# A change to a kernel

A Trainium2 kernel in Tile. Each change is traced through the code before it is run; then its result is given, and at the end why.

## The inputs

From the reference program:

~~~python
D_MODEL = 2048
BATCH = 1
SEQ = 512
DEPTH = 1
DEC_BATCH = 8
DEC_SEQ = 4
PAST_LEN = 2048
PAGE_SIZE = 128
HEAD_DIM = 64
D_CONV = D_MODEL // 2
N_HEADS = (D_MODEL // 2) // HEAD_DIM
D_ATTN = N_HEADS * HEAD_DIM
D_MIX = D_CONV + D_ATTN
CONV_A_WIDTH = 31
DIL_PATTERNS = ((128, 1), (512, 4), (2048, 16))
WIN_MAX = max(w for w, _ in DIL_PATTERNS)
ROPE_THETA = 10000.0
D_FF = 5632
FFN_CONV_WIDTH = 3
EPS = 1e-6
NEG_INF = -1e30
kernel_name = 'hymba_conformer_dilated_convffn_step'
_drawn_inputs = setup_inputs
def setup_inputs(seed: int = 0) -> dict:
    key = jax.random.key(seed)
    ks = jax.random.split(key, 26)
    def nrm(k, shape, s):
        return jax.random.normal(k, shape, jnp.float32) * s
    wb = min(WIN_MAX, PAST_LEN)
    L = DEPTH
    return {
        'x_prompt': nrm(ks[0], (BATCH, SEQ, D_MODEL), 1.0),
        'x_sample': nrm(ks[1], (DEC_BATCH, DEC_SEQ, D_MODEL), 1.0),
        'cache_win_k': nrm(ks[2], (L, DEC_BATCH, wb, N_HEADS, HEAD_DIM), 1.0),
        'cache_win_v': nrm(ks[3], (L, DEC_BATCH, wb, N_HEADS, HEAD_DIM), 1.0),
        'state_conv_a': nrm(ks[4], (L, DEC_BATCH, CONV_A_WIDTH - 1, D_CONV), 0.5),
        'state_ffn_conv': nrm(ks[5], (L, DEC_BATCH, FFN_CONV_WIDTH - 1, 2 * D_FF), 0.5),
        'c_prompt': nrm(ks[6], (BATCH, D_MODEL), 1.0),
        'c_sample': nrm(ks[7], (DEC_BATCH, D_MODEL), 1.0),
        'norm_mix_g': 1.0 + nrm(ks[8], (L, D_MODEL), 0.02),
        'norm_ffn_g': 1.0 + nrm(ks[9], (L, D_MODEL), 0.02),
        'w_ada': nrm(ks[10], (L, D_MODEL, 6 * D_MODEL), 0.5 * D_MODEL ** -0.5),
        'b_ada': nrm(ks[11], (L, 6 * D_MODEL), 0.02),
        'w_in': nrm(ks[12], (L, D_MODEL, 2 * D_CONV + 3 * D_ATTN), D_MODEL ** -0.5),
        'conv_a_w': nrm(ks[13], (L, CONV_A_WIDTH, D_CONV), CONV_A_WIDTH ** -0.5),
        'conv_a_b': nrm(ks[14], (L, D_CONV), 0.02),
        'ln_a_g': 1.0 + nrm(ks[15], (L, D_CONV), 0.02),
        'ln_a_b': nrm(ks[16], (L, D_CONV), 0.02),
        'q_norm_g': 1.0 + nrm(ks[17], (L, HEAD_DIM), 0.02),
        'k_norm_g': 1.0 + nrm(ks[18], (L, HEAD_DIM), 0.02),
        'w_out': nrm(ks[19], (L, D_MIX, D_MODEL), D_MIX ** -0.5),
        'w_up': nrm(ks[20], (L, D_MODEL, 2 * D_FF), D_MODEL ** -0.5),
        'ffn_conv_w': nrm(ks[21], (L, FFN_CONV_WIDTH, 2 * D_FF), FFN_CONV_WIDTH ** -0.5),
        'ffn_conv_b': nrm(ks[22], (L, 2 * D_FF), 0.02),
        'w_down': nrm(ks[23], (L, D_FF, D_MODEL), D_FF ** -0.5),
    }
def setup_inputs(seed=0):
    import zlib
    import numpy as np
    out = dict(_drawn_inputs(seed))
    spreads = {}
    factors = {'norm_mix_g': 2.77,
     'norm_ffn_g': 2.921,
     'conv_a_b': 8.0,
     'ln_a_g': 8.0,
     'ln_a_b': 8.0,
     'q_norm_g': 8.0,
     'k_norm_g': 2.839,
     'ffn_conv_b': 8.0}
    for name, (base, spread) in spreads.items():
        noise = np.random.default_rng([zlib.crc32(name.encode()), seed]).standard_normal(out[name].shape)
        drawn = base * np.exp(spread * noise) if base else spread * noise
        out[name] = __import__('jax').numpy.asarray(drawn.astype(out[name].dtype))
    for name, factor in factors.items():
        out[name] = (out[name] * factor).astype(out[name].dtype)
    return out
~~~

## The kernel

This version passes the check below. Parts that the changes do not touch are left out, as marked.

~~~python
from collections import deque
from contextlib import ExitStack
from functools import partial
from itertools import chain
import numpy as np
import concourse.bass as bass
import concourse.tile as tile
from concourse import mybir
F32 = mybir.dt.float32
F32R = mybir.dt.float32r
AF = mybir.ActivationFunctionType
ALU = mybir.AluOpType
AX = mybir.AxisListType
PSUM = bass.MemoryType.PSUM
P = 128
D = 2048
KT = D // P
SEQ = 512
DB = 8
DT = 4
HALF = 272
HP = 256
HS = 16
N_HEADS = 16
HD = 64
NP = N_HEADS // 2
DC = 1024
CT = DC // P
W_CONV = 31
D_FF = 5632
FT = D_FF // P
UT = 2 * FT
PAST = 2048
EPS = 1e-6
NEG = -1e30
PATTERNS = ((128, 1), (512, 4), (2048, 16))
NOLD = 896
NKEY = NOLD + DB * DT
USEG = 2 + SEQ
UW = USEG + DB * (2 + DT)
UN = UW - 2
CHUNK = 4
NCHUNK = FT // CHUNK
RAW_W = 3
RAW_S = 4
W_BUFS = 5
T_BUFS = 4
QKR = 4
XB = 1
RATE = 2.4
FRATE = 4
TAPS = 3
SIDE2 = 4
PLAN = "h1 a2 h2 a3 h3 a4 h4 a5 h5 a6 a7 h6 m s q7 n v7"
RAW_G = 4
Q = 8
YM = 3
PLAIN = 3
NFIRST = 8
FIRST = ((0, 1), (1, 1), (2, 2), (4, 2), (6, 2), (8, 2), (10, 2), (12, 2), (14, 2))
ADA_STAGES = ([(k, 16 + k, n) for k, n in FIRST] + [(32, 36, 4), (40, 44, 4)] +
              [(48 + k, 64 + k, 4) for k in (0, 4, 8, 12)] + [(80, 84, 4), (88, 92, 4)])
VISITS = ([(f % CHUNK, f + 1 - min(f + 1, CHUNK), min(f + 1, CHUNK), 0 if f == CHUNK else None)
# ... lines 64 to 67 left out
OFF_IDENT, OFF_ONES, OFF_BLK = 0, 128, 256
OFF_HMASK = 384
C_SMALL = 392
C_ROPE = 2 * 2 * HALF
C_PM = 4 * P
C_SM = NKEY
def sample_positions():
    pos = np.arange(PAST)
    keep = (pos >= PAST - 512) | (pos % 16 < DT)
    return pos[keep]
def log_mult(delta):
    m = np.zeros(delta.shape, np.int64)
    for window, dil in PATTERNS:
        m += (delta >= 0) & (delta <= window) & (delta % dil == 0)
    return np.where(m > 0, 8.0 * np.log(np.maximum(m, 1)), NEG).astype(np.float32)
def token_positions():
    s = np.tile(PAST + np.arange(DT), DB // 2)
    return np.concatenate([np.arange(256), s, np.arange(256, 512), s])
def constants():
# ... lines 87 to 96 left out
    rope = np.concatenate([np.tile(cos, (4, 1)), np.tile(np.concatenate([-sin, sin]), (2, 1))], axis=1)
# ... lines 98 to 106 left out
def build(ctx, tc, A):
    nc = tc.nc
    def pool(name, bufs=1, space=None, side=None, to=ctx):
        kw = {"name": name, "bufs": bufs}
        if space is not None:
            kw["space"] = space
        if side is not None:
            kw["side"] = side
        return to.enter_context(tc.tile_pool(**kw))
# ... lines 116 to 123 left out
    def f32(p, shape, name, **kw):
        return p.tile(shape, F32, name=name, **kw)
    def main_ps():
        return ps_main.tile([P, 2, 512], F32, name="acc")
    def halves(t):
        return t[:, :, 0:HALF]
    def pv(t):
        return t[:, :, 0:HP]
    def sv(t):
        return t[:, :, HP:HALF]
    def sv4(t):
        return t[:, :, HP:HALF].rearrange("p c (b t) -> p c b t", t=DT)
    def strided(view, dims):
        return bass.AP(view.tensor, view.offset, [list(view.ap[0])] + dims)
    def per_batch(ap):
        return ap.rearrange("p (c b o) -> p c b o", c=2, o=1).broadcast_to([P, 2, DB // 2, DT])
# ... lines 140 to 162 left out
    def raw_tile():
        return rs.tile([P, 1024], F32, name="raw_s", bufs=RAW_S)
    def load_w(src):
        raw = wp.tile([P, 1024], F32, name="raw_w", bufs=RAW_W)
        ins = nc.sync.dma_start(raw, src).ins
        return raw.rearrange("p (u a m) -> p u a m", u=2, m=P), ins
    def split_w(r3):
        hi = wp.tile([P, 4, P], F32R, name="whi", bufs=3)
        lo = wp.tile([P, 4, P], F32R, name="wlo", bufs=3)
        pace[0] = split(hi, lo, r3)
        return hi, lo
    def at(x, k):
        return [t[:, k] for t in x]
    def mm3(out, whi, wlo, xhi, xlo, start, stop):
        prods = ((whi, xhi), (whi, xlo), (wlo, xhi))
        for i, (w, x) in enumerate(prods):
            for c in range(2):
                nc.tensor.matmul(out[:, c, 0:HALF], lhsT=w, rhs=x[c],
                                 start=start and i == 0, stop=stop and i == 2)
    def mm_unit(out, src, xhi, xlo, k0, start, stop):
        raw, ins = load_w(src)
        for u in range(2):
            hi, lo = split_w(raw[:, u])
            tick(TAPS)
            for a in range(4):
                k = 4 * u + a
                mm3(out, hi[:, a, :], lo[:, a, :], at(xhi, k0 + k), at(xlo, k0 + k),
                    start and k == 0, stop and k == 7)
        return ins
    def mm_pair_unit(outs, src, xhi, xlo, k0, start, stop):
        raw, _ = load_w(src)
        for u in range(2):
            hi, lo = split_w(raw[:, u])
            for a in range(4):
                k = 2 * u + a // 2
                mm3(outs[a % 2], hi[:, a, :], lo[:, a, :], at(xhi, k0 + k), at(xlo, k0 + k),
                    start and k == 0, stop and k == 3)
    def run(*gens):
        for g in gens:
            for _ in g:
                pass
# ... lines 204 to 208 left out
    def tick(n):
        credit[0] = min(credit[0] + n, len(background))
        while credit[0] >= 1:
            credit[0] -= 1
            with tc.issue_after(pace[0]):
                background.popleft()()
    def interleave(main, side, rate):
        due = 0.0
        for n, _ in enumerate(main):
            if n % 2:
                next(pend[0], None)
            due += rate
            while due >= 1.0:
                due -= 1.0
                next(side, None)
    def ada_loads(s, get):
        n = ADA_STAGES[s][2]
        for i in range(KT * n // 4):
            t = get()
            nc.sync.dma_start(t, A[f"w_ada{s}"][i])
            yield t
    def behind(ins, rest):
        with tc.issue_after(ins):
            rest()
    def ada_stage(psp, tmp, s, loaded=None, banks=None):
# ... lines 234 to 236 left out
        ps = banks[0] if banks is not None else psp.tile([P, 512], F32, name="x", bufs=XB)
        loaded = loaded or ada_loads(s, raw_tile)
        def unit(i, t, first, last):
            for k in range(per):
                kt = per * i + k
                for j in range(groups):
                    c = w * (groups * k + j)
                    ins = nc.tensor.matmul(ps[32 * j:32 * j + 9, 0:w], lhsT=silc[:, kt, :], rhs=t[:, c:c + w],
                                           start=first and k == 0, stop=last and k == per - 1).ins
            return ins
# ... lines 247 to 257 left out
        st = tmp.tile([P, 256], F32, name="ast", bufs=1)
# ... lines 259 to 262 left out
        pt = banks[1] if banks is not None else psp.tile([P, 512], F32, name="m")
# ... lines 264 to 267 left out
        for u, t0 in enumerate((t_a, t_b)):
            nc.vector.tensor_tensor(
# ... lines 270 to 272 left out
                op=ALU.add)
    def scale_fold(base, gains, k0, n):
        m = modT[:, base + k0:base + k0 + n, :]
        nc.vector.scalar_tensor_tensor(
            m, m, 1.0, gains[:, k0:k0 + n].rearrange("p (k o) -> p k o", o=1).broadcast_to([P, n, 9]),
            op0=ALU.add, op1=ALU.mult)
    def wtile(tmp):
        return tmp.tile([P, 2, HALF], F32, name="w", bufs=W_BUFS)
    def newton(dst, r, v, tmp, add, mul):
        a = wtile(tmp)
        nc.vector.scalar_tensor_tensor(a, v, add, r, op0=ALU.add, op1=ALU.mult)
        nc.vector.scalar_tensor_tensor(a, a, mul, r, op0=ALU.mult, op1=ALU.mult)
        nc.vector.scalar_tensor_tensor(dst, a, 1.5, r, op0=ALU.add, op1=ALU.mult)
    def rstd_from(ps, n, tmp, dst):
        r = wtile(tmp)
        nc.scalar.activation(r, halves(ps), AF.Ln, bias=eps_t[:, 0:1], scale=1.0 / n)
        nc.scalar.activation(r, r, AF.Exp, scale=-0.5)
        newton(dst, r, halves(ps), tmp, n * EPS, -0.5 / n)
    def sumsq(acc, src, tmp, first):
        if first:
            nc.scalar.activation(acc, src, AF.Square)
        else:
            sq = wtile(tmp)
            nc.scalar.activation(sq, src, AF.Square)
            nc.vector.tensor_tensor(acc, acc, sq, op=ALU.add)
    def ones_sum(ps, w, src, start=True, stop=True):
        for c in range(2):
            nc.tensor.matmul(ps[:, c, 0:HALF], lhsT=w, rhs=src[:, c, :], start=start, stop=stop)
    def modulated(xk, rstd, sc, sh, hi, lo, xn):
        nc.vector.tensor_tensor(xn, xk, rstd, op=ALU.mult)
        nc.scalar.activation(pv(xn), pv(xn), AF.Identity, bias=modT[:, sh, 0:1], scale=modT[:, sc, 0:1])
        nc.vector.tensor_tensor(sv4(xn), sv4(xn), per_batch(modT[:, sc, 1:9]), op=ALU.mult)
        nc.vector.tensor_tensor(sv4(xn), sv4(xn), per_batch(modT[:, sh, 1:9]), op=ALU.add)
        if hi is None:
            return
        for c in range(2):
            split(hi[c], lo[c], xn[:, c])
    def gated_add(dst, ps, gate, tmp):
        nc.vector.scalar_tensor_tensor(pv(dst), pv(ps), modT[:, gate, 0:1], pv(dst),
                                       op0=ALU.mult, op1=ALU.add)
        t = tmp.tile([P, 2, HS], F32, name="tg", bufs=2)
        nc.vector.tensor_tensor(t.rearrange("p c (b t) -> p c b t", t=DT), sv4(ps),
                                per_batch(modT[:, gate, 1:9]), op=ALU.mult)
        nc.vector.tensor_tensor(sv(dst), sv(dst), t, op=ALU.add)
    pinned = [False]
    def pin(ins):
        return tc.keep_in_program_order(ins) if pinned[0] else ins
    def split(hi, lo, src):
        pin(nc.scalar.copy(hi, src))
        return pin(nc.vector.tensor_tensor(lo, src, hi.bitcast(F32), op=ALU.subtract)).ins
    def hl_tiles():
        return tuple(zip(*(hl_half(c) for c in range(2))))
    def hl_half(c):
        return [hlp.tile([P, KT, HALF], F32R, name=f"h{n}{c}") for n in ("hi", "lo")]
    def half_tile():
        return halfp.tile([P, 8, 2, HALF], F32, name="half")
# ... lines 329 to 344 left out
    def qkr_tile():
        return wk.tile([P, 2, HALF], F32, name="qkr", bufs=QKR)
# ... lines 347 to 358 left out
        ins = nc.scalar.activation(sq, xh[k // 8][:, k % 8], AF.Square).ins
# ... lines 360 to 362 left out
    with tc.issue_after(ins):
        nc.scalar.dma_start(rope, A["c_rope"])
        nc.scalar.dma_start(pm, A["c_pm"])
    def first_tile(t, blocks, k0, n):
        ps = main_ps()
        for a, (hi, lo) in enumerate(blocks):
            mm3(ps, hi, lo, xhi_k(k0 + a), xlo_k(k0 + a), a == 0, a == n - 1)
        if k0 == 0:
            nc.scalar.copy(part[:, t], halves(ps))
        else:
            nc.vector.tensor_tensor(part[:, t], halves(ps), part[:, t], op=ALU.add)
    def xhi_k(k):
        return at(hhi, k)
    def xlo_k(k):
        return at(hlo, k)
    def first_tiles(s, k0, n):
        for g in range(n):
            raw, _ = load_w(A[f"w_in0_{s}"][g])
            for u in range(2):
                hi, lo = split_w(raw[:, u])
                for j in range(4 // n):
                    first_tile((8 // n) * g + (4 // n) * u + j,
                               [(hi[:, n * j + a, :], lo[:, n * j + a, :]) for a in range(n)], k0, n)
                yield
    for s, (k0, n) in enumerate(FIRST):
# ... lines 388 to 397 left out
    def qk_tile(src, n, dst_new, hp):
# ... lines 399 to 406 left out
        for c in range(2):
            s_ps = psm.tile([P, 512], F32, name="m")
# ... lines 409 to 423 left out
    def attn_prompt(hp, qr, kr, vt):
        rows = [slice(HD * par, HD * par + HD) for par in range(2)]
        for qi in range(4):
            n = P * (qi + 1)
            shared = qi < 2
            def m_tile():
                return psm.tile([P, 512], F32, name="m")
            def t_tile():
                return wk.tile([P, 512], F32, name="t2k", bufs=T_BUFS)
# ... lines 433 to 444 left out
            for par, s_ps in enumerate(sps):
                p = both[:, 256 * par:256 * par + 256] if shared else t_tile()
                st = wk.tile([P, 3], F32, name="st", bufs=8)
# ... lines 448 to 479 left out
    def project(t):
        if t < 4:
            return part[:, t]
        ps = main_ps()
        mm_unit(ps, w_in[t, 0], hhi, hlo, 0, True, False)
        yield
        mm_unit(ps, w_in[t, 1], hhi, hlo, 8, False, True)
        src = wtile(wk)
        nc.scalar.copy(src, halves(ps))
        yield
        return src
    early = {}
    def q_part(hp):
        src = yield from project(3 * hp)
        early[hp] = qk_tile(src, 0, qs, hp)
    def qk_pair(hp):
        if hp not in early:
            yield from q_part(hp)
        qr = early.pop(hp)
        src = yield from project(3 * hp + 1)
        kr = qk_tile(src, 1, kn, hp)
        nc.scalar.dma_start(A["o_k_p"][hp], pv(kr))
        early[hp] = qr, kr
        heads_qk.add(hp)
    def v_part(hp):
# ... lines 505 to 508 left out
        vt = wk.tile([P, 4, P], F32, name="vt", bufs=1)
        t_ps = psm.tile([P, 512], F32, name="m")
# ... lines 511 to 517 left out
    def qkv(hp):
        return chain(qk_pair(hp), v_part(hp))
    def finish_attention():
        yield from pend[0]
    def ada_rest(stages, psp, tmp):
        for s in stages:
            yield from ada_stage(psp, tmp, s)
    def gate_tile(ps_g):
        sig = wtile(wk)
        sig_ins = nc.scalar.activation(sig, halves(ps_g), AF.Sigmoid).ins
        with tc.issue_after(sig_ins):
            nc.scalar.preload_act_table_set("natural_log_exp_and_others")
        return sig
    def conv_tile(i, ps_v, sig, g_p=None, g_s=None):
        if g_p is None:
            g_p = r2p.tile([P, 30 + SEQ], F32, name="g_p", bufs=2)
            g_s = r2p.tile([P, DB, 30 + DT], F32, name="g_s", bufs=2)
# ... lines 535 to 541 left out
        def win(j):
            return g_p[:, j:j + SEQ].rearrange("p (c n) -> p c n", c=2)
        def tap(j):
            nc.vector.scalar_tensor_tensor(pa, win(j), cw[:, i, j:j + 1], pa, op0=ALU.mult, op1=ALU.add)
        def sample(c):
            pr = wk.tile([P, 4, DT, W_CONV + 1], F32, name="t2k", bufs=T_BUFS)
            win_s = strided(g_s[:, 4 * c:4 * c + 4, :], [[30 + DT, 4], [1, DT], [1, W_CONV]])
            taps = cw[:, i, 0:W_CONV].rearrange("p (a o j) -> p a o j", a=1, o=1).broadcast_to([P, 4, DT, W_CONV])
            nc.vector.tensor_tensor(pr[:, :, :, 0:W_CONV], win_s, taps, op=ALU.mult)
            nc.vector.tensor_reduce(sv4(acc)[:, c], pr[:, :, :, 0:W_CONV], axis=AX.X, op=ALU.add)
            if c:
                nc.vector.tensor_scalar(sv(acc), sv(acc), cw[:, i, W_CONV:W_CONV + 1], None, op0=ALU.add)
                nc.scalar.dma_start(A["o_ca_s"][i], g_s)
# ... lines 555 to 558 left out
        if i:
            background.append(lambda: nc.gpsimd.tensor_tensor(asum, acc, asum if i > 1 else mixA[:, 0], op=ALU.add))
    def conv_group(i):
        sig = None
        for t in (1, 0):
            ps = main_ps()
            for h in range(2):
                mm_unit(ps, w_in[24 + 2 * i + t, h], hhi, hlo, 8 * h, h == 0, h == 1)
                if h and t:
                    sig = gate_tile(ps)
                elif h:
                    conv_tile(i, ps, sig)
                yield
    hk = NOLD // 2
    def attn_sample(j):
        while not {2 * j, 2 * j + 1} <= heads_qk:
            yield
        qb = r2p.tile([P, DB, 2, 32], F32, name="qb")
# ... lines 577 to 584 left out
        p = r2p.tile([P, NKEY], F32, name="p")
        st = wk.tile([P, 6], F32, name="sst", bufs=2)
        for h in range(2):
            w = hk + 32 * h
            s_ps = psm.tile([P, 512], F32, name="x", bufs=XB)
            for o in range(2):
                for n in range(2):
# ... lines 592 to 596 left out
                    for g in range(4):
                        nc.tensor.matmul(s_ps[32 * g:32 * g + 32, 0:hk], lhsT=qb[:, 2 * g + o, n, :],
                                         rhs=ks[g], start=o == 0 and n == 0, stop=o == 1 and n == 1,
                                         skip_group_check=True)
                    if h:
                        for g in range(4):
                            nc.tensor.matmul(s_ps[32 * g:32 * g + 32, hk:w], lhsT=qb[:, 2 * g + o, n, :],
                                             rhs=kn[:, 2 * j + n].rearrange("p c n -> p (c n)"),
                                             start=False, stop=o == 1 and n == 1, skip_group_check=True)
                yield
            nc.vector.tensor_tensor_reduce(p[:, h * hk:h * hk + w], s_ps[:, 0:w], smk[:, h * hk:h * hk + w], scale=1.0,
# ... lines 608 to 614 left out
        o_ps = psm.tile([P, 512], F32, name="x", bufs=XB)
        for kt in range(8):
            w = P if kt < 7 else 32
            if kt == 4:
                while not {2 * j, 2 * j + 1} <= heads:
                    yield
                vnew = r2p.tile([DB * DT, 1, 256], F32, name="vnew")
                t_ps = psm.tile([P, 512], F32, name="m")
                for n in range(2):
                    nc.tensor.transpose(t_ps[0:32, P * n:P * n + P], vn[:, 2 * j + n].rearrange("p c n -> p (c n)"), ident)
                nc.scalar.copy(vnew[:, 0], t_ps[0:32, 0:256])
            if kt % 4 == 0:
                t_ps = psm.tile([P, 512], F32, name="m")
                for q in range(4):
                    wq = P if kt + q < 7 else 32
                    nc.tensor.transpose(t_ps[0:wq, P * q:P * q + P], p[:, P * (kt + q):P * (kt + q) + wq], ident)
                pT = wk.tile([P, 512], F32, name="t2k", bufs=T_BUFS)
                if kt == 0:
# ... lines 633 to 644 left out
            for g in range(4):
                c0 = P * (kt % 4) + 32 * g
                nc.tensor.matmul(o_ps[32 * g:32 * g + 32, :], lhsT=pT[0:w, c0:c0 + 32], rhs=rhs[g],
                                 start=kt == 0, stop=kt == 7)
            yield
        om = wk.tile([P, 8, HD], F32, name="t2k", bufs=T_BUFS)
        nc.vector.tensor_tensor(om, o_ps.rearrange("p (h d) -> p h d", d=HD),
                                hmask.rearrange("p (h o) -> p h o", o=1).broadcast_to([P, 8, HD]), op=ALU.mult)
        od = wk.tile([P, HD], F32, name="t2k", bufs=T_BUFS)
        nc.vector.tensor_reduce(od, om.rearrange("p h d -> p d h"), axis=AX.X, op=ALU.add)
        t_ps = psm.tile([P, 512], F32, name="m")
        nc.tensor.transpose(t_ps[0:HD, 0:P], od, ident)
        src = t_ps[0:HD, 0:P].rearrange("p (c b n r t) -> p c b n r t", c=2, n=2, r=2, t=DT)
        for n in range(2):
# ... lines 659 to 674 left out
    def stages(a, b):
        return ada_rest(range(len(FIRST) + a, len(FIRST) + b), psm, wk)
# ... lines 677 to 679 left out
    def ln_mean():
        tick(len(background))
        ps = main_ps()
        ones_sum(ps, ones, asum)
        ln["mean"] = wtile(wk)
        nc.scalar.activation(ln["mean"], halves(ps), AF.Copy, scale=-1.0 / DC)
        yield
    def ln_var():
        ps = main_ps()
        for i in range(CT):
            nc.vector.tensor_tensor(mixA[:, i], mixA[:, i], ln["mean"], op=ALU.add)
            sq = wtile(wk)
            nc.scalar.activation(sq, mixA[:, i], AF.Square)
            ones_sum(ps, ones, sq, start=i == 0, stop=i == CT - 1)
        ln["rstd"] = wtile(wk)
        rstd_from(ps, DC, wk, ln["rstd"])
        yield
    def ln_apply():
        for i in range(CT):
            nc.vector.tensor_tensor(mixA[:, i], mixA[:, i], ln["rstd"], op=ALU.mult)
            ins = nc.scalar.activation(mixA[:, i], mixA[:, i], AF.Silu, bias=cw[:, i, W_CONV + 2:W_CONV + 3],
                                       scale=cw[:, i, W_CONV + 1:W_CONV + 2]).ins
        with tc.issue_after(ins):
            nc.scalar.preload_act_table_set("natural_log_exp_and_others")
        yield
# ... lines 705 to 707 left out
    mhi, mlo = hl_tiles()
    def split_mixed(k0, src):
        for i in range(0, 8, 2):
            for c in range(2):
                split(mhi[c][:, k0 + i:k0 + i + 2], mlo[c][:, k0 + i:k0 + i + 2], src[:, i:i + 2, c])
    split_mixed(0, mixA)
    x2 = [half_tile()]
    nc.scalar.dma_start(x2[0], A["xT"][:, 0:8])
    def gated(m, ps, tmp):
        gated_add(x2[m // 8][:, m % 8], ps, G1 + m, tmp)
    def first_pair(h, tmp):
        pss = [main_ps(), main_ps()]
        for q in range(2):
            mm_pair_unit(pss, A["w_out0"][2 * h + q], mhi, mlo, 8 * h + 4 * q, q == 0, q == 1)
            yield
        for j in range(2):
            gated(j, pss[j], tmp)
    def conv_half():
        yield from first_pair(0, wk)
        for m in range(2, 8):
            ps = main_ps()
            mm_unit(ps, A["w_out"][m, 0], mhi, mlo, 0, True, True)
            gated(m, ps, wk)
            yield
    side = chain(finish_attention(), side)
    interleave(conv_half(), side, SIDE2)
    run(side)
    scale_fold(SC2, g_ffn, 0, KT)
    nc.scalar.dma_start(A["o_k_n"], kn)
    nc.scalar.dma_start(A["o_v_n"], vn)
# ... lines 738 to 745 left out
    psf = pool("psf", bufs=4, space=PSUM)
    x2.append(half_tile())
    nc.scalar.dma_start(x2[1], A["xT"][:, 8:16])
    ssum2 = op.tile([P, 2, HALF], F32, name="ssum", bufs=1)
    def finished(m):
        nc.scalar.dma_start(A["o_y"][m], x2[m // 8][:, m % 8])
    def rest():
        yield from first_pair(1, op)
        for m in range(2):
            finished(m)
            sumsq(ssum2, x2[0][:, m], op, m == 0)
        for m in range(2, KT - 2):
            ps = main_ps()
            for h in range(1 if m < 8 else 0, 2):
                yield mm_unit(ps, A["w_out"][m, h], mhi, mlo, 8 * h, h == 0 or m < 8, h == 1)
            gated(m, ps, op)
            finished(m)
            sumsq(ssum2, x2[m // 8][:, m % 8], op, False)
    last_ada = len(FIRST) + 7
    raw_g = deque()
    loads = ada_loads(last_ada, lambda: og.tile([P, 1024], F32, name="raw_g", bufs=RAW_G))
    def loaded():
        while True:
            yield raw_g.popleft()
    ada = ada_stage(psf, op, last_ada, loaded(), [psf.tile([P, 512], F32, name="b") for _ in range(2)])
    for i, ins in enumerate(rest()):
        if ins is not None and i >= 2:
            if i >= 5 and i % 2:
                for _ in range(2):
                    next(ada, None)
            with tc.issue_after(ins):
                t = next(loads, None)
            if t is not None:
                raw_g.append(t)
    run(ada)
    def kept(src):
        hi = og.tile([P, 4, P], F32R, name="ghi", bufs=8)
        lo = og.tile([P, 4, P], F32R, name="glo", bufs=8)
        split(hi, lo, src)
        return hi, lo
    def mm_half(out, hi, lo, xhi, xlo, c, k0, start, stop):
        for a in range(4):
            for q, (w, x) in enumerate(((hi, xhi), (hi, xlo), (lo, xhi))):
                ins = nc.tensor.matmul(out[:, 0:HALF], lhsT=w[:, a], rhs=x[c][:, k0 + a],
                                       start=start and a == 0 and q == 0, stop=stop and a == 3 and q == 2,
                                       skip_group_check=True).ins
        return ins
    def gated_half(m, c, ps):
        dst = x2[m // 8][:, m % 8, c]
        nc.vector.scalar_tensor_tensor(dst[:, 0:HP], ps[:, 0:HP], modT[:, G1 + m, 0:1], dst[:, 0:HP],
                                       op0=ALU.mult, op1=ALU.add)
        t = op.tile([P, HS], F32, name="th", bufs=2)
        gate = modT[:, G1 + m, 1 + 4 * c:5 + 4 * c].rearrange("p (b o) -> p b o", o=1).broadcast_to([P, DB // 2, DT])
        nc.vector.tensor_tensor(t.rearrange("p (b t) -> p b t", t=DT),
                                ps[:, HP:HALF].rearrange("p (b t) -> p b t", t=DT), gate, op=ALU.mult)
        nc.vector.tensor_tensor(dst[:, HP:HALF], dst[:, HP:HALF], t, op=ALU.add)
    rstd2 = op.tile([P, 2, HALF], F32, name="rstd", bufs=1)
    def squared(m, c, first):
        sq = wtile(op)[:, c]
        nc.scalar.activation(sq, x2[m // 8][:, m % 8, c], AF.Square)
        if first:
            nc.vector.tensor_tensor(ssum2[:, c], ssum2[:, c], sq, op=ALU.add)
        return sq
    def norm_half(c, sq, ins):
        ps = bank()[:, 0:HALF]
        with tc.issue_after(ins):
            nc.tensor.matmul(ps, lhsT=ones, rhs=ssum2[:, c], start=True, stop=False)
            nc.tensor.matmul(ps, lhsT=ones, rhs=sq, start=False, stop=True)
        r, a = wtile(op)[:, c], wtile(op)[:, c]
        nc.scalar.activation(r, ps, AF.Ln, bias=eps_t[:, 0:1], scale=1.0 / D)
        nc.scalar.activation(r, r, AF.Exp, scale=-0.5)
        nc.vector.scalar_tensor_tensor(a, ps, D * EPS, r, op0=ALU.add, op1=ALU.mult)
        nc.vector.scalar_tensor_tensor(a, a, -0.5 / D, r, op0=ALU.mult, op1=ALU.mult)
        nc.vector.scalar_tensor_tensor(rstd2[:, c], a, 1.5, r, op0=ALU.add, op1=ALU.mult)
    def bank():
        return psf.tile([P, 512], F32, name="b")
    def normalized(c, h, j, n):
        x = x2[h][:, j:j + n, c]
        r = rstd2[:, c].rearrange("p (o n) -> p o n", o=1).broadcast_to([P, n, HALF])
        pin(nc.vector.tensor_tensor(x, x, r, op=ALU.mult))
        k = 8 * h + j
        xs = x[:, :, HP:HALF].rearrange("p k (b t) -> p k b t", t=DT)
        for base, alu in ((SC2, ALU.mult), (SH2, ALU.add)):
            m = modT[:, base + k:base + k + n, 1 + 4 * c:5 + 4 * c].rearrange("p k (b o) -> p k b o", o=1)
            pin(nc.vector.tensor_tensor(xs, xs, m.broadcast_to([P, n, DB // 2, DT]), op=alu))
    def shifted(c, h, j, n):
        for i in range(j, j + n):
            k = 8 * h + i
            x = x2[h][:, i, c, 0:HP]
            pin(nc.scalar.activation(x, x, AF.Identity, bias=modT[:, SH2 + k, 0:1], scale=modT[:, SC2 + k, 0:1]))
    def blocks(c, h, j, n):
        k = 8 * h + j
        split(bhi[c][:, k:k + n], blo[c][:, k:k + n], x2[h][:, j:j + n, c])
    def combine(j, n):
        b11, b12, b21, b22 = (x2[h][:, j:j + n, c] for h in range(2) for c in range(2))
        pin(nc.vector.tensor_tensor(b11, b12, b11, op=ALU.subtract))
        yield
        split(T1[0][:, j:j + n], T1[1][:, j:j + n], b11)
        yield
        pin(nc.vector.tensor_tensor(b12, b22, b12, op=ALU.subtract))
        yield
        split(T3[0][:, j:j + n], T3[1][:, j:j + n], b12)
        yield
        pin(nc.vector.tensor_tensor(b22, b22, b11, op=ALU.subtract))
        yield
        split(T2[0][:, j:j + n], T2[1][:, j:j + n], b22)
        yield
        pin(nc.vector.tensor_tensor(b21, b21, b22, op=ALU.subtract))
        yield
    copies = [(n, b, i) for n in "kv" for b in range(DB) for i in range(8)]
    def shift_cache(ins, n=1):
        for _ in range(n):
            if copies:
                name, b, i = copies.pop(0)
                with tc.issue_after(ins):
                    nc.sync.dma_start(
                        A[f"o_{name}_s"][b, i * D2D:(i + 1) * D2D].rearrange("(p f) -> p f", p=P),
                        A[f"cache_{name}"][b, DT * DC + i * D2D:DT * DC + (i + 1) * D2D].rearrange("(p f) -> p f", p=P))
    def mm1(out, whi, wlo, xhi, xlo, start, stop):
        for i, (w, x) in enumerate(((whi, xhi), (whi, xlo), (wlo, xhi))):
            nc.tensor.matmul(out[:, 0:HALF], lhsT=w, rhs=x, start=start and i == 0, stop=stop and i == 2,
                             skip_group_check=True)
    def direct(f, outs, load, step):
        for h in range(2):
            raws = [load(A["w_up"][t, h]) for t in (f, FT + f)]
            shift_cache(raws[1][1])
            for u in range(2):
                for i, (raw, _) in enumerate(raws):
                    hi, lo = split_w(raw[:, u])
                    step(h, u, i)
                    for a in range(4):
                        k = 4 * u + a
                        b1, b2 = at(bhi, 8 * h + k), at(blo, 8 * h + k)
                        for q, (w, x) in enumerate(((hi, b1), (hi, b2), (lo, b1))):
                            for c in range(2):
                                nc.tensor.matmul(outs[i][c][:, 0:HALF], lhsT=w[:, a], rhs=x[c],
                                                 start=h == 0 and k == 0 and q == 0, stop=h == 1 and k == 7 and q == 2,
                                                 skip_group_check=True)
    def halves_of(ts):
        return [[t[:, c] for c in range(2)] for t in ts]
    todo = [(c, h, j, 4) for c in range(2) for h in range(2) for j in (0, 4)]
    prep = deque()
    for n, chunk in enumerate(todo):
        prep.append((normalized, chunk))
        prep.append((shifted, chunk))
        if n:
            prep.append((blocks, todo[n - 1]))
    prep.append((blocks, todo[-1]))
    def prepare(n):
        for _ in range(min(n, len(prep))):
            step, chunk = prep.popleft()
            step(*chunk)
    def first_weights(n):
        h, u, i = n // 4, n // 2 % 2, n % 2
        if not u:
            raws[i] = load_w(A["w_up"][i * FT, h])
            if i:
                shift_cache(raws[i][1])
        return kept(raws[i][0][:, u])
    bhi, blo = [None, None], [None, None]
    keep, first, raws = [], [], [None, None]
    accs = [main_ps(), main_ps()]
    for c in range(2):
        for i, m in enumerate((KT - 2, KT - 1)):
            for h in range(2):
                raw = None
                if c == 0:
                    raw, _ = load_w(A["w_out"][m, h])
                for u in range(2):
                    n = 4 * i + 2 * h + u
                    if c == 0:
                        keep.append(kept(raw[:, u]))
                    hi, lo = keep[n]
                    ins = mm_half(accs[c][:, i], hi, lo, mhi, mlo, c, 8 * h + 4 * u, h == 0 and u == 0, h == 1 and u == 1)
                    if c and n == 1:
                        norm_half(0, sq, ins)
                        bhi[0], blo[0] = hl_half(0)
                    if c:
                        first.append(first_weights(n))
            gated_half(m, c, accs[c][:, i])
            sq = squared(m, c, i == 0)
            if c:
                finished(m)
    accs = [main_ps(), main_ps()]
    outs = [[[accs[c][:, i] for c in range(2)] for i in range(2)]]
    pinned[0] = True
    prepare(4)
    for c in range(2):
        for h in range(2):
            for u in range(2):
                for i in range(2):
                    n = 4 * h + 2 * u + i
                    hi, lo = first[n]
                    if i == 0:
                        prepare(3)
                    ins = mm_half(accs[c][:, i], hi, lo, bhi, blo, c, 8 * h + 4 * u, h == 0 and u == 0, h == 1 and u == 1)
                    if c == 0 and n == 0:
                        norm_half(1, sq, ins)
                        bhi[1], blo[1] = hl_half(1)
    hs.close()
    o2.close()
    o1.close()
    fs = ctx.enter_context(ExitStack())
    hf = pool("hf", to=fs)
    def operand(name):
        return [hf.tile([P, Q, HALF], F32R, name=name + n) for n in ("hi", "lo")]
    T1, T2, T3 = operand("t1"), operand("t2"), operand("t3")
    B11, B21, B22, T4 = ([t[c][:, k:k + 8] for t in (bhi, blo)] for c, k in ((0, 0), (0, 8), (1, 8), (1, 0)))
    fe = pool("fe", to=fs)
    fw = f32(fe, [P, UT, 4], "fw")
    nc.scalar.dma_start(fw, A["ffn_conv"])
    nraw = [0]
    def load_u(src):
        nraw[0] += 1
        if nraw[0] % 5 in (2, 4):
            raw = fe.tile([P, 1024], F32, name="raw_x", bufs=2)
            ins = nc.sync.dma_start(raw, src).ins
            return raw.rearrange("p (u a m) -> p u a m", u=2, m=P), ins
        return load_w(src)
    us = [f32(fe, [P, UW], n, bufs=1) for n in ("usg", "usv")]
    fp = None
    for t in us:
        nc.gpsimd.memset(t[:, 0:2], 0.0)
    def segments(t):
        return t[:, USEG:].rearrange("p (b w) -> p b w", w=2 + DT)
    def open_us(st_in, j):
        for i, t in enumerate(us):
            nc.scalar.copy(segments(t)[:, :, 0:2], st_in[:, 2 * j + i])
    def place(us, c, op, ps, t=None):
        prompt = us[:, 2 + HP * c:2 + HP * (c + 1)]
        sample = us[:, USEG:].rearrange("p (c b w) -> p c b w", c=2, w=2 + DT)[:, c, :, 2:]
        op(prompt, ps[:, 0:HP], t and t[:, 0:HP])
        op(sample, ps[:, HP:HALF].rearrange("p (b t) -> p b t", t=DT),
           t and t[:, HP:HALF].rearrange("p (b t) -> p b t", t=DT))
    def plus(out, ps, t):
        nc.vector.tensor_tensor(out, ps, t, op=ALU.add)
    def copied(out, ps, t):
        nc.scalar.copy(out, ps)
    def state_tile(c):
        st_in = fe.tile([P, 2 * CHUNK, DB, 2], F32, name="st_in", bufs=2)
        nc.scalar.dma_start(st_in, A["state_f"][c])
        return st_in
    def placed(outs, st_in, j):
        open_us(st_in, j)
        for t, out in zip(us, outs):
            for c in range(2):
                place(t, c, copied, out[c])
    def product(out, w, b, start, stop):
        for u in range(2):
            hi, lo = split_w(w[:, u])
            for a in range(4):
                k = 4 * u + a
                mm1(out, hi[:, a], lo[:, a], b[0][:, k], b[1][:, k], start and k == 0, stop and k == 7)
    def part_tile(name, bufs=1):
        return fe.tile([P, HALF], F32, name=name, bufs=bufs)
    def up_weights(f):
        g0, _ = load_u(A["w_up"][f, 0])
        v0, _ = load_u(A["w_up"][FT + f, 0])
        v1, ins = load_u(A["w_up"][FT + f, 1])
        shift_cache(ins)
        s1 = fe.tile([P, 1024], F32, name="sum", bufs=1).rearrange("p (u a m) -> p u a m", u=2, m=P)
        nc.vector.tensor_tensor(s1, v0, v1, op=ALU.add)
        nc.vector.tensor_tensor(v0, g0, v0, op=ALU.subtract)
        return g0, v0, v1, s1
    def up_mm(f, b1, b2, b3):
        a11, s3, a22, s1 = weights.pop(f)
        usg, usv = us
        a12, ins = load_u(A["w_up"][f, 1])
        shift_cache(ins)
        product(b1, a11, B11, True, True)
        p1 = part_tile("p1")
        nc.scalar.copy(p1, b1[:, 0:HALF])
        nc.vector.tensor_tensor(a11, s1, a11, op=ALU.subtract)
        product(b2, a12, B21, True, True)
        nc.vector.tensor_tensor(a12, a12, a11, op=ALU.subtract)
        place(usg, 0, plus, b2, p1)
        product(b1, a11, T2, False, True)
        u2 = part_tile("u2")
        nc.scalar.copy(u2, b1[:, 0:HALF])
        product(b3, s1, T1, True, True)
        p5 = fp.tile([P, HALF], F32, name="p5", bufs=1)
        nc.scalar.copy(p5, b3[:, 0:HALF])
        product(b1, s3, T3, False, True)
        u3 = part_tile("u3")
        nc.scalar.copy(u3, b1[:, 0:HALF])
        place(usv, 1, plus, p5, u3)
        product(b3, a12, B22, False, True)
        place(usg, 1, plus, b3, u2)
        product(b1, a22, T4, False, True)
        place(usv, 0, copied, b1)
    def up_conv(m, us, tails, slot):
        nc.gpsimd.tensor_copy(tails[:, slot, 0, :], us[:, SEQ:SEQ + 2])
        nc.gpsimd.tensor_copy(tails[:, slot, 1:9, :], segments(us)[:, :, DT:DT + 2])
        acc = fp.tile([P, UN], F32, name="ca", bufs=2)
        nc.scalar.activation(acc, us[:, 0:UN], AF.Identity, bias=fw[:, m, 3:4], scale=fw[:, m, 0:1])
        for j in (1, 2):
            nc.vector.scalar_tensor_tensor(acc, us[:, j:j + UN], fw[:, m, j:j + 1], acc, op0=ALU.mult, op1=ALU.add)
        return acc
    acts = {}
    def gated_act(f):
# ... lines 1046 to 1049 left out
        a = fp.tile([P, 2, HALF], F32, name="a", bufs=1)
        nc.vector.tensor_tensor(pv(a), gt[:, 0:SEQ].rearrange("p (c n) -> p c n", c=2),
                                vl[:, 0:SEQ].rearrange("p (c n) -> p c n", c=2), op=ALU.mult)
        def smp(t):
            return strided(t[:, USEG:UN], [[24, 2], [6, 4], [1, DT]])
        nc.vector.tensor_tensor(sv4(a), smp(gt), smp(vl), op=ALU.mult)
        hi = fp.tile([P, 2, HALF], F32R, name="ahi", bufs=5)
        lo = fp.tile([P, 2, HALF], F32R, name="alo", bufs=5)
# ... lines 1058 to 1060 left out
    def down(v, between=lambda: None):
        g, k0, n, extra = VISITS[v]
        if extra is not None:
            raw, _ = load_u(A["w_downx"][int(extra > 0)])
            xhi, xlo = split_w(raw[:, 0])
        for q in range(2):
            raw, ins = load_u(A["w_down"][v, q])
            if q:
                shift_cache(ins)
            pss = []
            for j in range(2):
                hi, lo = split_w(raw[:, j])
                pss.append(main_ps())
                for k in range(n):
                    ahi, alo = acts[k0 + k]
                    mm3(pss[j], hi[:, k, :], lo[:, k, :], ahi, alo, k == 0, k == n - 1 and extra is None)
                if extra is None:
                    summed(4 * g + 2 * q + j, pss[j])
            for j in range(2 if extra is not None else 0):
                ahi, alo = acts[extra]
                mm3(pss[j], xhi[:, 2 * q + j, :], xlo[:, 2 * q + j, :], ahi, alo, False, True)
                summed(4 * g + 2 * q + j, pss[j])
            if not q:
                between()
    def summed(m, ps):
        nym[0] += 1
        if spare and nym[0] % 2:
            ym = spare[nym[0] // 2 % len(spare)]
        else:
            ym = fp.tile([P, 2, HALF], F32, name="ym", bufs=YM)
        nc.scalar.activation(pv(ym), pv(ps), AF.Copy, scale=modT[:, G2 + m, 0:1])
        nc.vector.tensor_tensor(sv4(ym), sv4(ps), per_batch(modT[:, G2 + m, 1:9]), op=ALU.mult)
        nc.gpsimd.dma_start(A["o_y"][m], ym, accum_op=ALU.add)
    st_in = state_tile(0)
    tails, weights = [None], {}
    def tails_tile():
        tails[0] = fe.tile([P, 2 * CHUNK, 9, 2], F32, name="tails", bufs=2)
# ... lines 1098 to 1100 left out
    def while_sums(h, u, i):
        next(sums, None)
    outs.append([[bank(), bank()] for _ in range(2)])
    direct(1, outs[1], load_u, while_sums)
    def last_sums(h, u, i):
# ... lines 1106 to 1110 left out
        elif u == 0:
            j = 4 * i
            split(T4[0][:, j:j + 4], T4[1][:, j:j + 4], x2[1][:, j:j + 4, 0])
            if i:
                hx.close()
                fp = pool("fp", to=fs, side="right")
                pinned[0] = False
        elif i == 0:
            gated_act(0)
        else:
            weights[PLAIN] = up_weights(PLAIN)
    outs.append(halves_of([main_ps(), main_ps()]))
    direct(2, outs[2], load_u, last_sums)
    for f in range(1, PLAIN):
        placed(outs[f], st_in, f)
        gated_act(f)
    for f in range(PLAIN, FT):
# ... lines 1128 to 1135 left out
        def ahead():
            if f + 1 < FT:
                weights[f + 1] = up_weights(f + 1)
        for v in {3: (0,), 4: (1, 2)}.get(f, (f - 2,))[:-1]:
            down(v)
        if f < FT - 1:
            down({3: 0}.get(f, f - 2), ahead)
    spare.extend(t[:, 0:2 * HALF].rearrange("p (c n) -> p c n", c=2) for t in us)
    spare.append(fe.tile([P, 1024], F32, name="sum", bufs=1)[:, 0:2 * HALF].rearrange("p (c n) -> p c n", c=2))
# ... lines 1145 to 1147 left out
def tok(xp, xs):
    s = xs.reshape(DB * DT, -1)
    return np.concatenate([xp[0:256], s[0:16], xp[256:512], s[16:32]], axis=0)
def untok(y):
    p = np.concatenate([y[0:256], y[272:528]], axis=0)
    s = np.concatenate([y[256:272], y[528:544]], axis=0)
    return p, s
def chan(a, n):
    return np.asarray(a).reshape(n, P).T
def kernel(**inputs):
    import concourse.bacc as _bacc
    from concourse.bass_utils import run_bass_kernel_spmd as _run
    I = {k: np.asarray(v) for k, v in inputs.items()}
    small, rope, pm, sm = constants()
    def units(w, tiles):
        a = w.reshape(2, 8, P, -1, P)
        a = a.transpose(3, 0, 2, 1, 4)
        return np.ascontiguousarray(a[tiles].reshape(len(tiles), 2, P, 8 * P))
    xT = np.ascontiguousarray(tok(I["x_prompt"][0], I["x_sample"]).T.reshape(KT, P, 2, HALF).transpose(1, 0, 2, 3))
    c9 = np.concatenate([I["c_prompt"], I["c_sample"]], axis=0)
    cT = np.ascontiguousarray(c9.T.reshape(KT, P, 9).transpose(1, 0, 2))
    params = np.concatenate([chan(I["b_ada"][0], 96), chan(I["norm_mix_g"][0], KT), chan(I["norm_ffn_g"][0], KT),
                             np.zeros((P, 2), np.float32)], axis=1)
    conv_a = np.concatenate([I["conv_a_w"][0], I["conv_a_b"], I["ln_a_g"], I["ln_a_b"]], axis=0)
# ... lines 1172 to 1174 left out
    qk_g = np.stack([np.tile(np.roll(g, s), 2) for s in (0, HD // 2) for g in (I["q_norm_g"][0], I["k_norm_g"][0])],
                    axis=1)
    def pair_units(w, pairs):
        a = w.reshape(4, 4, P, -1, P)[:, :, :, pairs]
        return np.ascontiguousarray(a.transpose(3, 0, 2, 1, 4, 5).reshape(len(pairs), 4, P, 8 * P))
    a_tiles = [t for i in range(CT) for t in (i, CT + i)]
    qkv_tiles = [16 + 8 * n + hp for hp in range(NP) for n in range(3)]
    w_in = units(I["w_in"][0], np.array(qkv_tiles + a_tiles))
    w4 = I["w_in"][0].reshape(KT, P, -1, P)[:, :, np.array(qkv_tiles[:4] + [CT, 0, CT + 1, 1])].transpose(1, 2, 0, 3)
    w_in0 = {f"w_in0_{i}": w4[:, :, k:k + n].reshape(P, n, 1024).transpose(1, 0, 2) for i, (k, n) in enumerate(FIRST)}
    w_out0 = pair_units(I["w_out"][0], np.array([[0, 1]]))[0]
    wa = I["w_ada"][0].reshape(KT, P, 96, P)
    w_ada = {}
    for i, (t_a, t_b, n) in enumerate(ADA_STAGES):
# ... lines 1189 to 1191 left out
    w_out = units(I["w_out"][0], np.arange(16))
# ... lines 1193 to 1196 left out
    for v, (g, k0, n, extra) in enumerate(VISITS):
# ... lines 1198 to 1230 left out
    aps = {k: nc.dram_tensor(k, a.shape, mybir.dt.from_np(a.dtype), kind="ExternalInput").ap()
           for k, a in arrays.items()}
    for k, s in outs.items():
        aps[k] = nc.dram_tensor(k, s, F32, kind="ExternalOutput").ap()
# ... lines 1235 to 1237 left out
    R = {k: np.asarray(r[k]) for k in outs}
    yp, ys = untok(R["o_y"].reshape(D, 2 * HALF).T)
    def heads(a):
        return np.ascontiguousarray(a.reshape(DC, SEQ).T.reshape(1, 1, SEQ, N_HEADS, HD))
    def new_rows(a):
        return a.reshape(2, HD, NP, DB, DT).transpose(3, 4, 2, 0, 1).reshape(DB, DT, N_HEADS, HD)
    def window(old, new):
        return np.concatenate([old.reshape(DB, PAST - DT, N_HEADS, HD), new_rows(new)], axis=1)[None]
# ... lines 1246 to 1256 left out
~~~

## The check

Each version is built for the chip and then run in the instruction-level simulator with its race detector on. The run must end, and the outputs must be finite and agree with the reference within bounds. A version can fail by a data race, a semaphore race, a deadlock, NaN or inf, wrong values, a read of memory that it has not written, or a refusal by the build. The simulator fills memory that was never written with NaN and refuses most reads of bytes that still belong to an earlier tile. Tile gives a tile its slot at its first write; tiles of one tag take their slots in the order in which the code first writes them, while other ready work may be reordered; a deadlock over slots is found when the kernel is built.

## Change 1, to the kernel above

~~~diff
--- before.py
+++ after.py
@@ -786,9 +786,9 @@
     def mm_half(out, hi, lo, xhi, xlo, c, k0, start, stop):
         for a in range(4):
             for q, (w, x) in enumerate(((hi, xhi), (hi, xlo), (lo, xhi))):
-                ins = nc.tensor.matmul(out[:, 0:HALF], lhsT=w[:, a], rhs=x[c][:, k0 + a],
-                                       start=start and a == 0 and q == 0, stop=stop and a == 3 and q == 2,
-                                       skip_group_check=True).ins
+                ins = pin(nc.tensor.matmul(out[:, 0:HALF], lhsT=w[:, a], rhs=x[c][:, k0 + a],
+                                           start=start and a == 0 and q == 0, stop=stop and a == 3 and q == 2,
+                                           skip_group_check=True)).ins
         return ins
     def gated_half(m, c, ps):
         dst = x2[m // 8][:, m % 8, c]
@@ -905,23 +905,26 @@
     bhi, blo = [None, None], [None, None]
     keep, first, raws = [], [], [None, None]
     accs = [main_ps(), main_ps()]
+    for m in (KT - 2, KT - 1):
+        for h in range(2):
+            raw, _ = load_w(A["w_out"][m, h])
+            keep += [kept(raw[:, u]) for u in range(2)]
     for c in range(2):
         for i, m in enumerate((KT - 2, KT - 1)):
             for h in range(2):
-                raw = None
-                if c == 0:
-                    raw, _ = load_w(A["w_out"][m, h])
                 for u in range(2):
                     n = 4 * i + 2 * h + u
-                    if c == 0:
-                        keep.append(kept(raw[:, u]))
                     hi, lo = keep[n]
+                    pinned[0] = bool(c) and n == 0
                     ins = mm_half(accs[c][:, i], hi, lo, mhi, mlo, c, 8 * h + 4 * u, h == 0 and u == 0, h == 1 and u == 1)
                     if c and n == 1:
                         norm_half(0, sq, ins)
                         bhi[0], blo[0] = hl_half(0)
                     if c:
                         first.append(first_weights(n))
+                        pinned[0] = True
+                        prepare({2: 2, 4: 2, 5: 1, 6: 2}.get(n, 0))
+                    pinned[0] = False
             gated_half(m, c, accs[c][:, i])
             sq = squared(m, c, i == 0)
             if c:
@@ -929,14 +932,13 @@
     accs = [main_ps(), main_ps()]
     outs = [[[accs[c][:, i] for c in range(2)] for i in range(2)]]
     pinned[0] = True
-    prepare(4)
     for c in range(2):
         for h in range(2):
             for u in range(2):
                 for i in range(2):
                     n = 4 * h + 2 * u + i
                     hi, lo = first[n]
-                    if i == 0:
+                    if i == 0 and n:
                         prepare(3)
                     ins = mm_half(accs[c][:, i], hi, lo, bhi, blo, c, 8 * h + 4 * u, h == 0 and u == 0, h == 1 and u == 1)
                     if c == 0 and n == 0:
~~~

### Trace

1. Hunks in order.
 - `mm_half`: each matmul goes through `pin`. Operands, flags and the returned instruction are unchanged.
 - Hoist: the four `load_w(A["w_out"][m, h])` and eight `kept` calls move before the c loop. Tags touched are `raw_w` (3 slots) and `ghi`/`glo` (8 each).
 - c loop: `pinned[0]` is true for `mm_half` only at c=1, n=0. After `first_weights(n)` it is true for `prepare({2: 2, 4: 2, 5: 1, 6: 2}.get(n, 0))`, then false. This touches `x2`, `bhi[0]` and `blo[0]`.
 - Second loop: `prepare(4)` is removed, and the guard becomes `if i == 0 and n:`. This touches the time at which `bhi`/`blo` blocks are written for both values of c.

2. `pin` in `mm_half`. `pin(ins)` returns either `tc.keep_in_program_order(ins)` or `ins`. The new code applies `.ins` to the result, and `split` already has the same form, `return pin(nc.vector.tensor_tensor(...)).ins`. The type therefore holds. The matmuls write `accs[c][:, i]`, 272 of 512 columns of one bank, as before.

3. Hoist. Does the order of kept tiles still match `keep[n]` with n = 4i+2h+u? The new loop runs m=14 (h=0: 0,1; h=1: 2,3), then m=15 (4..7). That is the same index. `raw_w` has 3 slots for four loads. The fourth load waits for the two splits of the first raw, which wait on no later instruction. `ghi` has 8 slots for exactly 8 tiles, all live until c=1. Nothing before c=1 asks for a ninth.

4. Ninth and later `ghi` tiles. At c=1, n=0, `mm_half` reads keep[0], then `first_weights(0)` writes `ghi` number 9 into the slot of keep[0], whose last reader was just issued. At n=4 the same holds for keep[4], and at n=7 for keep[7]. Each wait points backwards in the code, and the pinned n=0 matmuls depend only on earlier weights, `mhi[1]`, `mlo[1]` and a bank. No cycle arises there.

5. The prep queue, written out. `todo` is (c,h,j): 0=(0,0,0), 1=(0,0,4), 2=(0,1,0), 3=(0,1,4), 4=(1,0,0), 5=(1,0,4), 6=(1,1,0), 7=(1,1,4). With N normalized, S shifted and B blocks, the queue is N0 S0, N1 S1 B0, N2 S2 B1, N3 S3 B2, N4 S4 B3, N5 S5 B4, N6 S6 B5, N7 S7 B6, B7. That makes 2+21+1 = 24 entries.

6. Early pops in the c=1 pass. At n=2: N0 S0. At n=4: N1 S1. At n=5: B0. At n=6: N2 S2. That is 7 in all. N0 reads `rstd2[:, 0]`, which `norm_half(0, sq, ins)` writes at n=1, so it is earlier in code. B0 writes `bhi[0][:, 0:4]`, and `hl_half(0)` ran at n=1. Its slot was that of `mhi[0]`, whose last readers are the c=0 `mm_half` calls, already issued. N2 touches `x2[1][:, 0:4, 0]`, while `gated_half` at c=1 touches `x2[1][:, 6]` and `[:, 7]` in half 1. These are disjoint.

7. Does `sq` at c=1, n=1 still mean the c=0, m=15 square? `sq = squared(...)` for c=1 first runs after n=3. It does, so `norm_half(0)` is fed the same two addends as before.

8. Second loop, c=0. At n=0 `if i == 0 and n` is false. `mm_half` reads k 0..3 of `bhi[0]`, written by B0. n=1 reads the same blocks. At n=2 the pops are B1 N3 S3, and k 4..7 is read, written by B1. At n=4: B2 N4 S4, and k 8..11 is read. At n=6: B3 N5 S5, and k 12..15 is read. N4 needs `rstd2[:, 1]`, written by `norm_half(1, sq, ins)` after n=0, and that is earlier. All of c=0 is supplied. Pops so far: 7+9 = 16.

9. Second loop, c=1. n is `4 * h + 2 * u + i`, with no c term, so it restarts at 0. Is `prepare(3)` skipped a second time? For c=1, h=0, u=0, i=0: n=0, and the guard `i == 0 and n` is false. The entry at the head of the queue, index 16, is B4, the first writer of `bhi[1][:, 0:4]`.
 The call issued is `mm_half(accs[1][:, 0], hi, lo, bhi, blo, 1, 0, True, False)`, which reads `x[c][:, k0 + a]`, that is `bhi[1][:, 0..3]` and `blo[1][:, 0..3]`.

10. Who writes those bytes before? `bhi[1], blo[1] = hl_half(1)` only makes fresh tiles of tags `hhi1` and `hlo1`. Their only writers are the `blocks` entries of chunks 4..7, through `split(bhi[c][:, k:k + n], ...)`. None of B4..B7 is among the 16 entries popped (the last three are B3 N5 S5). So at this matmul the tile has had no write at all. Its tag was last held by `mhi[1]`, so the bytes still carry the mixed activations of another tile.

11. Comparison with the removed schedule. There 4 + 4·3 = 16 entries were also popped by the end of c=0, and then `prepare(3)` at c=1, n=0 popped B4 N6 S6 just before the read. The new guard removes exactly that call.

12. Later trips at c=1. n=1 reads k 0..3, still unwritten. At n=2 the pops are B4 N6 S6, but k 4..7 is read, which is B5's work. At n=4: B5 N7 S7, but k 8..11 is read, which belongs to B6. At n=6: B6 B7, and k 12..15 is written. Three of the four groups read one block early.

13. Can scheduling rescue it? Dependencies follow the traced order, so a read traced before B4 gets no wait on B4. B4's write can only be ordered after the read. The matmuls are also pinned in TensorE program order. The read has no producer on any schedule.

14. Leftover consumers. `direct(1, ...)` comes after all 24 entries are popped (16+3+3+2), so `bhi[1]` is complete there. Only the f=0 accumulators for c=1 are affected. `last_sums` is partly left out and is not needed for this finding.

15. Weighing. The early pops, the hoist and the pinning close by code order. The certain fault is the matmul at c=1, n=0 reading `bhi[1][:, 0:4]` with no write before it, in a slot last held by `mhi[1]`. A slot is given only at the first write, so this should surface as a refused read of unwritten or foreign bytes. A scheduler stall over a slotless tile is a weaker alternative, and wrong numbers for f=0 would follow only if the read were let through. The forecast is a read of memory never written or still another tile's.

Verdict before the run: it reads memory that it has not written, or goes out of bounds (chance of passing: 3 in 100).

### Result

The version read memory that it had not written, or went out of bounds.

~~~text
RuntimeError: Attempt to read data for sbuf tensor hhi1_11883 (id: 1361) accessed memory that's potentially conflicting with
  - hhi1_9420 (line 326, 
~~~

## Trying a fix

Steps 9 and 10 found this: `hhi1_11883` is likely `bhi[1]`, and `hhi1_9420` likely `mhi[1]`, the earlier tile of tag `hhi1`; the message is cut at line 326. The guard must skip `prepare(3)` only when both `c` and `n` are 0, which also cures step 12's late blocks.

~~~diff
--- before.py
+++ after.py
@@ -939,5 +939,5 @@
                     n = 4 * h + 2 * u + i
                     hi, lo = first[n]
-                    if i == 0 and n:
+                    if i == 0 and (c or n):
                         prepare(3)
                     ins = mm_half(accs[c][:, i], hi, lo, bhi, blo, c, 8 * h + 4 * u, h == 0 and u == 0, h == 1 and u == 1)
~~~

Sixteen entries are popped by the end of c=0. At c=1, n=0 now pops B4 N6 S6, n=2 pops B5 N7 S7, and n=4 pops B6 B7, so each block is traced before its first read. The pinning, hoist and early pops stay. The remaining risk is a slot or ordering stall among pinned instructions that the first fault hid; the waits all point backwards in the code, so a pass is likely. Chance of passing: 87 in 100.

The patched version passed the check.

The run confirms that restoring the pop at c=1, n=0 removes the refused read, and it shows no second fault; the patched version was not run on a chip. It cures the fault and gives up no part of the change. "Must" is too strong: by count, one more entry popped before c=1 would also supply B4 in time (not run). Which tiles the two names stand for was marked likely.

## Why change 1 failed

The deciding rule is in the code and the check's description: a slot comes with the first write, and most reads of bytes that still belong to an earlier tile are refused, so this matmul's read needs an earlier write; `hl_half(1)` only names the tile. Before the change, `if i == 0:` called `prepare(3)` in both passes of c.

A chip would be harmed too: no write of these operands precedes the matmul in the code, so the f=0 sums for half 1 would use foreign data.

The trace in hindsight. The forecast was right, and steps 9 and 10 decided it. Recounted, these hold: 24 entries, 7 early, 16 by the end of c=0, and three of the four c=1 groups reading a block early. Step 1 leaves out that `pinned[0]` is still true during `first_weights(0)`, so its split is pinned as well; that plays no part in the fault. Step 10 is wrong that the `blocks` entries are the only writers: `T4` is `bhi[1][:, 0:8]` and `blo[1][:, 0:8]`, and `last_sums` writes it through `split(T4[0][:, j:j + 4], ...)`. That write comes later in the code than the matmul, so the finding stands. Step 11's "exactly that call" is too narrow: the guard also drops the call at c=0, n=0, and the 7 early pops stand in for that call's 3 entries and the 4 of `prepare(4)`. The result settles step 15's doubt between a scheduler stall and a refused read: the build finished and the read was refused. The hoist, the early pops and the pinned n=0 matmuls are borne out in the simulator by the patched version, which keeps all three. Steps 6 and 10 took it that each `hhi`/`hlo` tag has a single slot, but the line that makes `hlp` is left out. The message, which sets two `hhi1` tiles on conflicting bytes, supports this for `hhi1`. The missing write itself rests on printed lines only.

To carry over. When a queue of preparation steps is popped inside nested loops and a guard skips a pop, check whether the guarded index restarts in an outer loop, and count the queue at each consumer's first read in every outer pass.
